# A change to a kernel

A Trainium2 kernel in raw Bass. Each change is traced through the code before it is run; then its result is given, and at the end why.

## The inputs

From the reference program:

~~~python
D_MODEL = 1024
BATCH = 1
SEQ = 512
DEPTH = 2
GRID_W = 64
CTX_LEN = 256
N_EVEN = (DEPTH + 1) // 2
N_ODD = DEPTH // 2
EPS = 1e-6
ROPE_BASE = 10000.0
RET_HEADS = 4
RET_DK = 128
RET_DV = 128
RET_CHUNK = 128
RET_QK = RET_HEADS * RET_DK
RET_VW = RET_HEADS * RET_DV
LRU_WIDTH = 512
LRU_BLOCKS = 8
LRU_BLOCK = LRU_WIDTH // LRU_BLOCKS
LRU_CONV = 4
LRU_C = 8.0
AB_SPLITS = (RET_QK, 2 * RET_QK, 2 * RET_QK + RET_VW, 2 * RET_QK + 2 * RET_VW,
             2 * RET_QK + 2 * RET_VW + LRU_WIDTH)
AB_IN = 2 * RET_QK + 2 * RET_VW + 2 * LRU_WIDTH
AB_MIX = RET_VW + LRU_WIDTH
MLA_HEADS = 16
MLA_NOPE = 64
MLA_ROPE = 32
MLA_V = 64
MLA_Q_RANK = 384
MLA_KV_RANK = 256
MLA_IN = MLA_Q_RANK + MLA_KV_RANK + MLA_ROPE
MLA_Q_BLOCK = 128
MLA_SCALE = (MLA_NOPE + MLA_ROPE) ** -0.5
MOE_GROUPS = 4
MOE_PER_GROUP = 8
MOE_EXPERTS = MOE_GROUPS * MOE_PER_GROUP
MOE_TOPK = 2
MOE_HIDDEN = 512
MOE_BLOCK = 128
kernel_name = 'hybrid_retention_rglru_mla_hmoe_dit'
~~~

The reference program's inputs, by name, type and shape:

~~~text
x: float32 [1, 512, 1024]
c: float32 [1, 1024]
ctx: float32 [1, 256, 1024]
c_ctx: float32 [1024]
ada_w: float32 [2, 1024, 6144]
ada_b: float32 [2, 6144]
norm_g: float32 [2, 2, 1024]
ab_w_in: float32 [1, 1024, 3072]
ab_w_out: float32 [1, 1024, 1024]
ret_decay_logit: float32 [1, 2, 4]
lru_conv_w: float32 [1, 4, 512]
lru_conv_b: float32 [1, 512]
lru_gate_w: float32 [1, 2, 2, 8, 64, 64]
lru_gate_b: float32 [1, 2, 2, 512]
lru_lambda: float32 [1, 2, 512]
mla_w_in: float32 [1, 1024, 672]
mla_q_norm_g: float32 [1, 384]
mla_kv_norm_g: float32 [1, 256]
mla_w_uq: float32 [1, 384, 1536]
mla_w_ukv: float32 [1, 256, 2048]
mla_w_out: float32 [1, 1024, 1024]
moe_group_w: float32 [2, 1024, 4]
moe_group_b: float32 [2, 4]
moe_expert_w: float32 [2, 1024, 32]
moe_expert_b: float32 [2, 32]
moe_w_gate: float32 [2, 32, 1024, 512]
moe_w_up: float32 [2, 32, 1024, 512]
moe_w_down: float32 [2, 32, 512, 1024]
final_norm_g: float32 [1024]
~~~

## The kernel

This version passes the check below. Parts that the changes do not touch are left out, as marked.

~~~python
import math
from contextlib import ExitStack
import numpy as np
import concourse.bass as bass
from concourse import mybir
F32 = mybir.dt.float32
I32 = mybir.dt.int32
ALU = mybir.AluOpType
ACT = mybir.ActivationFunctionType
AX = mybir.AxisListType.X
P = 128
DM = 1024
SEQ = 512
CTX = 256
TOK = CTX + SEQ
DEPTH = 2
KD = DM // P
CT = CTX // P
NT = TOK // P
EPS = 1e-6
ROPE_BASE = 10000.0
GRID_W = 64
RH, RD = 4, 128
LW = 512
LT = LW // P
LB = 64
# ... lines 27 to 32 left out
G, EPG = 4, 8
E = G * EPG
HID = 512
HT_N = HID // P
CAP = P
ROUTES = G + E
BLOCKS = E + 2 * NT - 1
NONE = 4096
class Chain:
    def __init__(self, eng, sem, base=0):
        self.eng, self.sem, self.n = eng, sem, base
    def __call__(self, ins):
        self.n += 1
        ins.then_inc(self.sem, 1)
        self.eng.wait_ge(self.sem, self.n)
class Scope:
    def __init__(self, nc, tag):
        self.nc, self.tag, self.stack, self.sems = nc, tag, ExitStack(), []
# ... lines 51 to 58 left out
    def sb(self, name, shape, dt=F32, side=None):
        return self.stack.enter_context(self.nc.sbuf_tensor(f"{self.tag}_{name}", shape, dt, side=side))
    def ps(self, name, shape, dt=F32):
        return self.stack.enter_context(self.nc.psum_tensor(f"{self.tag}_{name}", shape, dt))
    def sem(self, name):
        self.sems.append(self.nc.alloc_semaphore(f"{self.tag}_{name}"))
        return self.sems[-1]
# ... lines 66 to 68 left out
    V = nc.vector
# ... lines 70 to 75 left out
def constants(nc, c):
    with Scope(nc, "const") as s:
        zeroed, made = s.sem("zeroed"), s.sem("made")
        block = s.block()
        @block.gpsimd
        def _(pool):
            nc.gpsimd.memset(c.ident[:], 0.0).then_inc(zeroed, 1)
            nc.gpsimd.memset(c.ones[:], 1.0).then_inc(zeroed, 1)
            pool.wait_ge(zeroed, 2)
            nc.gpsimd.affine_select(out=c.ident[:], in_=c.ident[:], compare_op=ALU.not_equal, fill=1.0,
                                    base=0, pattern=[[-1, P]], channel_multiplier=1).then_inc(made, 1)
            nc.gpsimd.affine_select(out=c.before[:], in_=c.ones[:], compare_op=ALU.is_gt, fill=0.0,
                                    base=0, pattern=[[1, P]], channel_multiplier=-1).then_inc(made, 1)
            pool.wait_ge(made, 2)
def carve(space):
    used = [0]
    def piece(_name, shape):
        size = math.prod(shape[1:])
        part = space[:, used[0]:used[0] + size]
# ... lines 95 to 99 left out
        return part
    return piece
class RowNorm:
    def __init__(self, nc, c, a, s, t0, x_ready, sb):
        self.nc, self.c, self.a, self.t0, self.x_ready, self.T = nc, c, a, t0, x_ready, NT - t0
        T = self.T
        self.g = sb("ng", [P, DM])
        self.junk = sb("njunk", [P, DM])
        self.ms, self.root, self.rstd, self.tmp = (s.sb(n, [P, T]) for n in ("nms", "nroot", "nrstd", "ntmp"))
        self.eps = s.sb("neps", [P, 1])
        self.g_ready, self.eps_set, self.sq_done, self.root_done = (
            s.sem(n) for n in ("norm_g_ready", "norm_eps_set", "norm_sq_done", "norm_root_done"))
    def square(self, act, t):
        nc, col = self.nc, slice(t, t + 1)
        if t == 0:
            act.wait_ge(self.eps_set, 1)
        self.x_ready(act, t)
        nc.scalar.activation(self.junk[:], self.c.X[:, self.t0 + t, :], ACT.Square,
                             accum_out=self.ms[:, col]).then_inc(self.sq_done, 1)
        act.wait_ge(self.sq_done, t + 1)
        nc.scalar.activation(self.root[:, col], self.ms[:, col], ACT.Sqrt, scale=1.0 / DM,
                             bias=self.eps[:]).then_inc(self.root_done, 1)
    def inverse(self, dve, link, t):
# ... lines 123 to 214 stand in the diff
        act.wait_ge(self.tr_done, 2 * t + 1)
        self.nc.scalar.copy(self.hT[:, 0:4, self.columns(t)], self.tp[0][:]).then_inc(self.ev_act, 1)
    def second_half(self, dve, t):
        if t >= self.ring:
# ... lines 219 to 224 stand in the diff
    link(V.tensor_tensor(tmp, rstd, rstd, ALU.mult))
    link(V.tensor_tensor(tmp, tmp, ms, ALU.mult))
    link(V.tensor_scalar(tmp, tmp, -0.5, 1.5, ALU.mult, ALU.add))
    link(V.tensor_tensor(rstd, rstd, tmp, ALU.mult))
PADL, PADR = CONV // 2, (CONV - 1) // 2
U_CTX = PADL
U_LAT = PADL + CTX + PADR + PADL
U_LEN = U_LAT + SEQ + PADR
def load_rows(eng, c, a, ready):
    for t in range(NT):
        rows = a["ctx"][0, t * P:(t + 1) * P, :] if t < CT else a["x"][0, (t - CT) * P:(t - CT + 1) * P, :]
        eng.dma_start(c.X[:, t, :], rows).then_inc(ready[t], 16)
def ab_project(nc, c, a, k, hT, rows, u, yT, space, gw, rest):
    with Scope(nc, "abp") as s:
        S = 2
# ... lines 240 to 243 left out
        NC = NW + LT
        NB = NC + 4 * LT
# ... lines 246 to 254 left out
        R, I = ([RI[:, (2 * n + i) * TOK:(2 * n + i + 1) * TOK] for i in range(2)] for n in range(2))
# ... lines 256 to 260 left out
        part = carve(rest)
# ... lines 262 to 267 left out
        PER = ROUNDS // DEPTH
# ... lines 269 to 277 left out
        bias0, bias = gt[:, 0:512], part("bias", [P, 512])
        craw = s.sb("craw", [P, 2, KD])
        sT = s.sb("sT", [P, KD, 32])
        scale, shift = s.sb("scale", [P, 2, KD]), s.sb("shift", [P, 2, KD])
        eps = s.sb("eps", [P, 1])
        ms, root, rstd, tmp = (s.sb(n, [P, NT]) for n in ("ms", "root", "rstd", "tmp"))
        ps = [s.ps(f"ps{i}", [P, 512]) for i in range(RB)]
# ... lines 285 to 307 left out
        block = s.block()
# ... lines 309 to 323 left out
        def ada_columns(r):
            l, part = divmod(r, PER)
# ... lines 326 to 328 left out
        def load_bias(eng, r, buf, ready):
            l, cols = ada_columns(r)
            for st in range(2):
                eng.dma_start(bias_rows(buf, st), a["ada_b"][l, cols].rearrange("(j n) -> j n", n=512)).then_inc(ready, 16)
        @block.sync
        def _(sp):
# ... lines 335 to 338 left out
            def ada_chunk(r, kk, buf, ready):
                l, cols = ada_columns(r)
                sp.dma_start(buf, a["ada_w"][l, :, cols].rearrange("(p k) n -> p k n", k=KD)[:, kk, :]).then_inc(ready, 16)
# ... lines 342 to 344 left out
            def clear_slots(b):
                lo = 0 if b >= E else P // 8
                sp.dma_start(c.ys[b * P + lo:(b + 1) * P, :].rearrange("p (a n) -> p a n", a=4),
                             zero[lo:, None, :].to_broadcast([P - lo, 4, DM // 4])).then_inc(z_stored, 16)
# ... lines 349 to 365 left out
            for i in range(len(groups)):
# ... lines 367 to 371 left out
                for n in range(len(ADA_AT)):
                    if ADA_AT[n] == i:
# ... lines 374 to 377 left out
                        if n % KD == KD - 1:
                            r = 1 + n // KD
                            l, cols = ada_columns(r)
# ... lines 381 to 658 left out
    def __init__(self, sync, early, gpsimd, vector, scalar, done):
        self.sync, self.early, self.gpsimd, self.vector, self.scalar, self.done = sync, early, gpsimd, vector, scalar, done
def small_tables(nc, a, k, s, lam, take, dm):
# ... lines 662 to 667 left out
        s.sem(n) for n in ("ready", "io", "e_in", "e_out", "tchain", "lg_ready", "xi_done", "dm_done", "dcols"))
# ... lines 669 to 689 left out
        link = Chain(dve, chain)
        V = nc.vector
# ... lines 692 to 709 left out
        link(V.scalar_tensor_tensor(out=k.sp[:], in0=acc[:], scalar=2.0, in1=z[:], op0=ALU.mult, op1=ALU.add))
# ... lines 711 to 718 left out
    def scalar(act):
# ... lines 720 to 724 left out
        for d in range(2):
            for h in range(RH):
                lg = k.lg[:, d * RH + h:d * RH + h + 1]
# ... lines 728 to 730 left out
def retention(nc, c, a, k, rows, qT, kT, w, w_ready, ms):
    ORDER = (list(range(NT)), list(range(CT))[::-1] + list(range(CT, NT))[::-1])
    with Scope(nc, "ret") as s:
        vz = [s.sb(f"vz{d}", [P, RH, RD]) for d in range(2)]
        st = s.sb("st", [P, 2, NT, RH, RD])
# ... lines 736 to 745 left out
        block = s.block()
        q_t, k_t, v_t = rows[:, 0], rows[:, 1], rows[:, 2]
        @block.sync
        def _(sp):
            sp.dma_start(w, a["ab_w_out"][0].rearrange("(k p) n -> p k n", p=P)).then_inc(w_ready, 16)
            load_rows(sp, c, a, [c.x_ready] * NT)
        @block.gpsimd
        def _(pool):
            for n in range(NT - 1):
                for d in range(2):
# ... lines 756 to 758 left out
                    nc.gpsimd.tensor_tensor(vz[d][:], v_t[:, t].rearrange("p (h e) -> p h e", h=RH),
                                            k.zeta[:, d, :, None].to_broadcast([P, RH, RD]), ALU.mult).then_inc(vz_done, 1)
# ... lines 761 to 820 left out
        def _(dve):
            link = Chain(dve, chain)
            V = nc.vector
            def sum_squares(t):
                dve.wait_ge(squared, t + 1)
                V.tensor_reduce(ms[:, t * RH:(t + 1) * RH], rows[:, 1, t].rearrange("p (h e) -> p h e", e=RD),
                                AX, ALU.add).then_inc(tail, 1)
            for n in range(NT - 1):
                for d in range(2):
# ... lines 830 to 833 left out
                    else:
                        dve.wait_ge(st_done, 2 * n)
                        link(V.tensor_tensor(st[:, d, nxt], st[:, d, t],
                                             k.dec[:, d, :, None].to_broadcast([P, RH, RD]), ALU.mult))
# ... lines 838 to 850 left out
def ab_output(nc, c, a, room, rows, yT, w, w_ready, ms, ew):
    with Scope(nc, "abo") as s:
        rT = rows[:, 2].rearrange("p t n -> p (t n)").rearrange("p (h n) -> p h n", h=RH)
        sg = rows[:, 3]
        used = carve(rows[:, 0:2].rearrange("p a t n -> p (a t n)"))
        tmp = [used(f"tmp{i}", [P, 512]) for i in range(2)]
        root, rstd, tm = (s.sb(n, [P, NT * RH]) for n in ("root", "rstd", "tm"))
        tp = [s.ps(f"tp{i}", [P, RH, P]) for i in range(2)]
        ps = [s.ps(f"ps{i}", [P, 512]) for i in range(4)]
# ... lines 860 to 886 stand in the diff
        @block.scalar
        def _(act):
            act.wait_ge(norm.eps_set, 1)
            nc.scalar.activation(root[:], ms[:], ACT.Sqrt, scale=1.0 / RD, bias=norm.eps[:]).then_inc(root_done, 1)
# ... lines 891 to 903 stand in the diff
            V = nc.vector
            V.memset(norm.eps[:], EPS).then_inc(norm.eps_set, 1)
            dve.wait_ge(root_done, 1)
            rms_rows(V, link, rstd[:], root[:], ms[:], tm[:], RD)
            for t in range(NT):
                link(V.tensor_tensor(ret[:, t].rearrange("p (h e) -> p h e", e=RD),
# ... lines 910 to 931 stand in the diff
                t, half = divmod(n, 2)
                if n >= 4:
                    pe.wait_ge(x_done, n - 3)
                for j in range(RH, KD):
                    nc.tensor.matmul(ps[n % 4][:], yT[:, j - RH, t * P:(t + 1) * P], w[:, j, half * 512:(half + 1) * 512],
                                     start=(j == RH), stop=False)
            def retained(n):
                t, half = divmod(n, 2)
                pe.wait_ge(tr_ev, t + 1)
                for j in range(RH):
# ... lines 942 to 947 stand in the diff
            for t in range(NT):
                pe.wait_ge(r_done, t + 1)
                if t >= 2:
                    pe.wait_ge(tr_ev, t - 1)
                for h in range(RH):
# ... lines 953 to 979 stand in the diff
                     .to_broadcast([P, DM])).then_inc(ready, 16)
PIECE = KD * HID
HOME_ROWS, HOME_W, HOME_Y = 4 * NT * QK, KD * DM, LT * TOK
def ab_layer(nc, c, a, k, home, room):
    with Scope(nc, "ab") as s:
        rows = home[:, 0:HOME_ROWS].rearrange("p (a t n) -> p a t n", a=4, t=NT)
        space = home[:, HOME_ROWS:HOME_ROWS + HOME_W]
        at_y = HOME_ROWS + HOME_W
        yT = home[:, at_y:at_y + HOME_Y].rearrange("p (c n) -> p c n", c=LT)
        gw = home[:, at_y + HOME_Y:].rearrange("p (d c n) -> p d c n", d=2, c=LT)
        with Scope(nc, "abh") as s2:
            u = s2.sb("u", [P, LT, U_LEN])
            ab_project(nc, c, a, k, c.hT, rows, u, yT, space, gw, room[:, k.tables:])
# ... lines 993 to 995 left out
        qT, kT = c.hT[:, 0:RH, :], c.hT[:, RH:2 * RH, :]
        retention(nc, c, a, k, rows, qT, kT, w, w_ready, ms)
        pieces = [home[:, i * PIECE:(i + 1) * PIECE] for i in range(6)]
        ew = ExpertWeights(nc, a, 0, [("g", 0), ("u", 0), ("d", 0)],
# ... lines 1000 to 1003 left out
def mla_inputs(nc, c, a, hT, k):
    L = NT - CT
# ... lines 1006 to 1008 left out
    with Scope(nc, "mlain") as s:
# ... lines 1010 to 1017 left out
        NK = NT
        ms, root, rstd, tmp = (s.sb(n, [P, NK + L]) for n in ("ms", "root", "rstd", "tmp"))
        eps = s.sb("eps", [P, 1])
        cs = s.sb("cs", [P, 2, L, ROPE // 2])
        ps = [s.ps(f"ps{i}", [P, 512]) for i in range(RB)]
        tp = [s.ps(f"tp{i}", [P, 4, P]) for i in range(2)]
        g_ready, mm, sq, root_done, chain, pchain, rows_done, tr, tr_ev, set_, rot, kr_done = (s.sem(n) for n in (
            "g_ready", "mm", "sq", "root_done", "chain", "pchain", "rows_done", "tr", "tr_ev", "set", "rot", "kr_done"))
        evs = [s.sem("ev_act"), s.sem("ev_dve")]
        block = s.block()
# ... lines 1028 to 1035 left out
        def evicted(eng, i):
            eng.wait_ge(evs[i % 2], i // 2 + 1)
# ... lines 1038 to 1050 left out
        def _(sp):
            sp.dma_start(g[:, 0:QR // P], a["mla_q_norm_g"][0].rearrange("(c p) -> p c", p=P),
                         allow_slow_non_contiguous=True).then_inc(g_ready, 16)
            sp.dma_start(g[:, QR // P:], a["mla_kv_norm_g"][0].rearrange("(c p) -> p c", p=P),
                         allow_slow_non_contiguous=True).then_inc(g_ready, 16)
            sp.dma_start(cs[:], a["mla_cs"]).then_inc(g_ready, 16)
            sp.dma_start(k.wkv[:], a["mla_w_ukv"][0].rearrange("(k p) n -> p k n", p=P)).then_inc(k.heads_ready, 16)
            sp.dma_start(k.wq[:], a["mla_w_uq"][0].rearrange("(k p) n -> p k n", p=P)).then_inc(k.heads_ready, 16)
        @block.gpsimd
        def _(pool):
            pool.wait_ge(tr_ev, NT)
# ... lines 1062 to 1080 left out
        def _(pe):
# ... lines 1082 to 1110 left out
            def turned(n, columns):
# ... lines 1112 to 1131 left out
        def _(act):
# ... lines 1133 to 1136 left out
            def square(n, rows, width):
                nc.scalar.activation(junk[:, 0:width], rows, ACT.Square, accum_out=ms[:, n:n + 1]).then_inc(sq, 1)
                act.wait_ge(sq, n + 1)
# ... lines 1140 to 1158 left out
        def _(dve):
# ... lines 1160 to 1166 left out
            def inverse(n, lo, hi, width):
                cols = slice(lo, hi)
                dve.wait_ge(root_done, n)
                rms_rows(V, link, rstd[:, cols], root[:, cols], ms[:, cols], tmp[:, cols], width)
# ... lines 1171 to 1206 left out
def attention(nc, c, a, k):
    L = NT - CT
# ... lines 1209 to 1215 left out
    with Scope(nc, "att") as s:
# ... lines 1217 to 1223 left out
        tp = [s.ps(f"tp{i}", [P, 3, P]) for i in range(2)]
        pv = [s.ps(f"pv{i}", [P, 512]) for i in range(2)]
        sc_done, mx, ex, inv_done, scaled, tr, ev_a, ev_d, pv_done, o_done = (
            s.sem(n) for n in ("sc_done", "mx", "ex", "inv_done", "scaled", "tr", "ev_a", "ev_d", "pv_done", "o_done"))
        block = s.block()
        def place(n):
# ... lines 1230 to 1232 left out
        def _(sp):
            sp.dma_start(k.wo[:], a["mla_w_out"][0].rearrange("(k p) n -> p k n", p=P)).then_inc(k.wo_ready, 16)
            load_gates(sp, c, k.gate, k.gate_ready, 1, 0, 1)
            sp.wait_ge(k.gate_ready, 16)
        @block.tensor
        def _(pe):
# ... lines 1239 to 1262 left out
            for n in range(N):
                if n + 2 < N:
                    scores(n + 2)
                pe.wait_ge(scaled, n + 1)
# ... lines 1267 to 1278 left out
        def _(act):
            def evict(n):
# ... lines 1281 to 1283 left out
                nc.scalar.copy(place(n)[:, 0:3, :], tp[0][:]).then_inc(ev_a, 1)
# ... lines 1285 to 1302 left out
        def _(dve):
# ... lines 1304 to 1310 left out
            def scale(n):
                i = slice(n % R, n % R + 1)
                dve.wait_ge(ex, n + 1)
                V.reciprocal(inv[:, i], tot[:, i]).then_inc(inv_done, 1)
                dve.wait_ge(inv_done, n + 1)
                V.tensor_scalar(pr[n % R], pr[n % R], inv[:, i], None, ALU.mult).then_inc(scaled, 1)
            def evict(n):
# ... lines 1318 to 1320 left out
                V.tensor_copy(place(n)[:, 3:6, :], tp[1][:]).then_inc(ev_d, 1)
            maximum(0)
            for n in range(N):
                if n + 1 < N:
                    maximum(n + 1)
                scale(n)
                if n >= 1:
                    evict(n - 1)
            evict(N - 1)
def mla_output(nc, c, a, k, ew):
    L = NT - CT
    with Scope(nc, "mlao") as s:
        w = k.wo
        oT = k.QT[:, 0:KD, :]
        tmp = [k.cqT[:, i, :] for i in range(2)]
# ... lines 1336 to 1356 stand in the diff
                if n >= 4:
                    pe.wait_ge(x_done, n - 3)
                for j in range(KD):
# ... lines 1360 to 1396 stand in the diff
    k.KT = k.held.sb("KT", [P, AH, TOK], side="right")
    k.cqT = s.sb("cqT", [P, QR // P, SEQ])
    k.ckT = s.sb("ckT", [P, KVR // P, TOK])
    k.V = k.held.sb("V", [P, NT, AH * VD], side="right")
    IN = QR + KVR + ROPE
    k.w_in = k.V[:].rearrange("p t n -> p (t n)")[:, 0:KD * IN].rearrange("p (k n) -> p k n", k=KD)
    k.kv = k.cqT[:].rearrange("p c n -> p (c n)").rearrange("p (t n) -> p t n", t=NT)
    k.kr = s.sb("kr", [P, NT, ROPE])
# ... lines 1405 to 1408 left out
def mla_layer(nc, c, a, k):
    L = NT - CT
    with Scope(nc, "mlak") as s:
        k.gate = s.sb("gate", [P, 1, DM])
        k.gate_ready, k.heads_ready, k.wo_ready = (s.sem(n) for n in ("gate_ready", "heads_ready", "wo_ready"))
        k.q = c.hT[:].rearrange("p k n -> p (k n)").rearrange("p (t n) -> p t n", t=L)
        k.QT = s.sb("QT", [P, AH, L * P])
# ... lines 1416 to 1419 left out
        with Scope(nc, "mlawo") as s1:
# ... lines 1421 to 1423 left out
            ew = ExpertWeights(nc, a, 1, [("g", 0), ("u", 0), ("d", 0), ("g", 1)])
            mla_output(nc, c, a, k, ew)
    return ew
class Routing:
    def __init__(self, gpsimd, tensor, vector, listed):
        self.gpsimd, self.tensor, self.vector, self.listed = gpsimd, tensor, vector, listed
def routing(nc, c, layer, t0, r, s, take, take_low, banks):
    T = NT - t0
    OVB = T * 2 - 1
    STEPS = T - 1
    NB = E + OVB
# ... lines 1435 to 1456 left out
    lps = banks[2][:, 0:NB]
    io_ready, limit_set, m_done, pos_done, chain, hots_done, list_done, listed = (
        s.sem(n) for n in ("io_ready", "limit_set", "m_done", "pos_done", "rchain", "hots_done", "list_done", "listed"))
    def gpsimd(pool):
        def index(out, pattern, base, mult=0):
# ... lines 1462 to 1473 left out
    def tensor(pe):
# ... lines 1475 to 1478 left out
        pe.wait_ge(m_done, 1)
# ... lines 1480 to 1482 left out
        nc.tensor.matmul(cps, c.ones[:], both, start=True, stop=True).then_inc(pos_done, 1)
# ... lines 1484 to 1490 left out
    def vector(dve):
        link = Chain(dve, chain)
        V = nc.vector
# ... lines 1494 to 1507 left out
        link(V.scalar_tensor_tensor(out=e8[3], in0=e8[1], scalar=-1e30, in1=e8[0], op0=ALU.mult, op1=ALU.add))
# ... lines 1509 to 1512 left out
        V.tensor_tensor(both.rearrange("p t e -> p (t e)"), pick[:, 0, :], pick[:, 1, :], ALU.add).then_inc(m_done, 1)
# ... lines 1514 to 1532 left out
        link(V.scalar_tensor_tensor(out=starts, in0=starts, scalar=float(E - 1), in1=ioE,
                                    op0=ALU.add, op1=ALU.subtract))
        of_expert(starts, start)
        link(V.scalar_tensor_tensor(out=blk, in0=nb, scalar=0.0, in1=start, op0=ALU.is_gt, op1=ALU.mult))
# ... lines 1537 to 1544 left out
        link(V.scalar_tensor_tensor(out=row, in0=nb, scalar=-float(CAP), in1=pos, op0=ALU.mult, op1=ALU.add))
# ... lines 1546 to 1549 left out
        link(V.scalar_tensor_tensor(out=r.slot[:, 0:2 * T], in0=blk, scalar=float(CAP), in1=row,
                                    op0=ALU.mult, op1=ALU.add))
# ... lines 1552 to 1562 left out
class ExpertWeights:
    def __init__(self, nc, a, layer, early, freed=(), late=None, y_space=None):
        self.a, self.layer, self.early, self.freed, self.late, self.y_space = a, layer, early, freed, late, y_space
        self.scope = Scope(nc, f"moew{layer}").__enter__()
        self.buf = {}
        self.gu_ready = [self.scope.sem(f"gu_ready{i}") for i in range(SLOTS)]
        self.d_ready = [self.scope.sem(f"d_ready{i}") for i in range(SLOTS)]
        self.h_stored = [self.scope.sem(f"h_stored{i}") for i in range(2)]
        self.place(early)
        for kind, q, space in (*freed, *([late] if late else [])):
            self.buf[kind, q] = space.rearrange("p (k n) -> p k n", k=HT_N if kind == "d" else KD)
    def place(self, pieces):
        for kind, q in pieces:
            shape = [P, HT_N, DM] if kind == "d" else [P, KD, HID]
# ... lines 1577 to 1603 left out
    def __init__(self, sync, gpsimd, tensor, scalar, vector):
        self.sync, self.gpsimd, self.tensor, self.scalar, self.vector = sync, gpsimd, tensor, scalar, vector
def further_blocks(nc, c, a, layer, t0, r, s, buf, before):
    T = NT - t0
    OVB = T * 2 - 1
    wg, wu, wd, idx, spare, xg, xT, sg, h, hT, y, xps, gps, ups, hps, yps = buf
    w_ready, idx_done, x_ready, xtr, xt, gu, sg_done, h_done, htr, ht, down, y_done, stored = (
        s.sem(n) for n in ("m_w_ready", "m_idx_done", "m_x_ready", "m_xtr", "m_xt", "m_gu", "m_sg_done", "m_h_done",
                           "m_htr", "m_ht", "m_down", "m_y_done", "m_stored"))
# ... lines 1613 to 1695 left out
    def __init__(self, weights, rows, stores):
        self.weights, self.rows, self.stores = weights, rows, stores
def experts(nc, c, a, layer, t0, r, w):
    with Scope(nc, f"exp{layer}") as s:
        S = len(w.g)
# ... lines 1701 to 1706 left out
        spare = s.sb("spare", [1, 1])
# ... lines 1708 to 1713 left out
        hT = take("hT", [P, HT_N, P])
# ... lines 1715 to 1722 left out
        x_ready = [s.sem(f"x_ready{i}") for i in range(S)]
# ... lines 1724 to 1738 left out
        block = s.block()
# ... lines 1740 to 1936 left out
                def store(rows):
                    act.wait_ge(y_act, n + 2)
                    act.wait_ge(y_dve, n + 2)
                    act.dma_start(ys[bass.ds(n, 1), 0:rows].rearrange("o p n -> (o p) n"), y[q][0:rows, :]).then_inc(y_free[q], 16)
# ... lines 1941 to 2023 left out
def combine(nc, c, a, layer, t0, r, prefetch=None):
    T = NT - t0
# ... lines 2026 to 2029 left out
        weighed, x_done, chain = s.sem("weighed"), s.sem("x_done"), s.sem("chain")
        gate = s.sb("gate", [P, 1 if t0 else 2, DM])
# ... lines 2032 to 2035 left out
        norm = FinalNorm(nc, c, a, s, t0, tile_done)
        block = s.block()
        @block.sync
        def _(sp):
            load_gates(sp, c, gate, gate_ready, layer, 1, 1 if t0 else 2)
            sp.wait_ge(got[0], 32)
            norm.load(sp)
            if prefetch:
                prefetch(sp)
            norm.store(sp)
# ... lines 2046 to 2098 left out
        def _(pe):
            for t in range(T):
                norm.transpose(pe, t)
def combine_into_mla(nc, c, a, r, m):
    T = NT
    layer = 0
# ... lines 2105 to 2108 left out
        gate = s.sb("gate", [P, 2, DM])
# ... lines 2110 to 2112 left out
        cols = s.sb("cols", [P, 5, KD])
        tp = [s.ps(f"tp{i}", [P, 4, P]) for i in range(4)]
# ... lines 2115 to 2121 left out
        norm = RowNorm(nc, c, a, s, 0, lambda eng, t: eng.wait_ge(x_done, t + 1), s.sb)
        block = s.block()
        @block.sync
        def _(sp):
            for st in range(2):
                sp.dma_start(laid[2 * st * KD:(2 * st + 2) * KD, :],
                             c.mods[st, 1, 0:2 * DM].rearrange("(k p) -> k p", p=P)).then_inc(laid_ready, 16)
            sp.dma_start(laid[4 * KD:, :], a["norm_g"][1, 0].rearrange("(k p) -> k p", p=P)).then_inc(laid_ready, 16)
            load_gates(sp, c, gate, gate_ready, layer, 1, 2)
            sp.wait_ge(got[0], 32)
            load_w_in(sp, a, m)
# ... lines 2133 to 2199 left out
            def inverse(t):
                col = slice(t, t + 1)
                dve.wait_ge(norm.root_done, t + 1)
                V.reciprocal(norm.rstd[:, col], norm.root[:, col]).then_inc(inverted, 1)
# ... lines 2204 to 2283 left out
    def __init__(self, nc, c, a, s, t0, x_ready):
        super().__init__(nc, c, a, s, t0, x_ready, s.sb)
        self.o = s.sb("o", [P, self.T, DM])
        self.o_done, self.stored = s.sem("o_done"), s.sem("stored")
# ... lines 2288 to 2290 left out
    def store(self, sp):
        for t in range(self.T):
            sp.wait_ge(self.o_done, t + 1)
            sp.dma_start(self.c.out[0, t * P:(t + 1) * P, :], self.o[:, t, :]).then_inc(self.stored, 16)
        sp.wait_ge(self.stored, 16 * self.T)
    def prepare(self, dve):
        self.nc.vector.memset(self.eps[:], EPS).then_inc(self.eps_set, 1)
        dve.wait_ge(self.g_ready, 16)
    def scale(self, dve, link, t):
        self.inverse(dve, link, t)
        self.nc.vector.scalar_tensor_tensor(out=self.o[:, t, :], in0=self.c.X[:, self.t0 + t, :],
                                            scalar=self.rstd[:, t:t + 1], in1=self.g[:],
                                            op0=ALU.mult, op1=ALU.mult).then_inc(self.o_done, 1)
    def shift(self, pool, t):
        pass
    transpose = first_half = shift
    def second_half(self, eng, t, copy):
        pass
# ... lines 2309 to 2311 left out
    c.mods = nc.dram_tensor("mods", (2, DEPTH, 6 * DM), F32, kind="Internal").ap()
    c.h_rows = nc.dram_tensor("h_rows", (TOK, DM), F32, kind="Internal").ap()
# ... lines 2314 to 2316 left out
        c.X = s.sb("X", [P, NT, DM])
        c.hT = s.sb("hT", [P, KD, TOK])
        c.lg = s.sb("lg", [P, NT, ROUTES])
        c.ident, c.ones, c.before = (s.sb(n, [P, P]) for n in ("ident", "ones", "before"))
        c.x_ready = s.sem("x_ready")
# ... lines 2322 to 2328 left out
                k.sp = s1.sb("sp", [P, 2 * RH + 2 * LT])
                k.lg = s1.sb("lg", [P, 2 * RH])
# ... lines 2331 to 2375 left out
~~~

## The check

Each version is built for the chip and then run in the instruction-level simulator with its race detector on. The run must end, and the outputs must be finite and agree with the reference within bounds. A version can fail by a data race, a semaphore race, a deadlock, NaN or inf, wrong values, a read of memory that it has not written, or a refusal by the build. The simulator fills memory that was never written with NaN and refuses most reads of bytes that still belong to an earlier tile.

## Change 1, to the kernel above

~~~diff
--- before.py
+++ after.py
@@ -123,92 +123,100 @@
         col = slice(t, t + 1)
         dve.wait_ge(self.root_done, t + 1)
         refined_rsqrt(self.nc, link, self.rstd[:, col], self.root[:, col], self.ms[:, col], self.tmp[:, col])
-class NormModulate(RowNorm):
-    def __init__(self, nc, c, a, s, layer, sub, t0, x_ready, h_out, h_stored, sb, logits, hT, ring):
-        super().__init__(nc, c, a, s, t0, x_ready, sb)
+class NormRoute(RowNorm):
+    def __init__(self, nc, c, a, s, layer, sub, t0, x_half, h_out, h_stored, sb, logits, side, hT, ring):
+        super().__init__(nc, c, a, s, t0, lambda eng, t: x_half(eng, 2 * t + 1), sb)
         self.layer, self.sub, self.h_out, self.h_stored, self.hT, self.ring = layer, sub, h_out, h_stored, hT, ring
         self.HB = len(h_stored)
         self.streams = range(1 if t0 else 2)
-        self.mb = sb("nmb", [P, len(self.streams), 2, DM])
+        S = len(self.streams)
+        self.mb = sb("nmb", [P, S, 2, DM])
         self.h = sb("nh", [P, self.HB, DM])
         self.tp = [s.ps(f"ntp{i}", [P, 4, P]) for i in range(2)]
-        self.lps = logits
+        self.lps, self.bps = logits, side[:, 0:S * ROUTES]
         self.rw = sb("nrw", [P, KD, ROUTES])
         self.rb = sb("nrb", [P, ROUTES])
-        self.rw_ready, self.lg_done, self.lg_out = (s.sem(n) for n in ("rw_ready", "lg_done", "lg_out"))
+        self.rows_w = sb("nrows_w", [P, KD, ROUTES])
+        self.cols = sb("ncols", [P, S, KD])
+        self.part = sb("npart", [P, S, ROUTES])
+        self.bias = sb("nbias", [P, S, ROUTES])
         self.m_ready, self.m_done, self.scaled, self.h_done, self.tr_done, self.ev_act, self.ev_dve = (
             s.sem(n) for n in ("norm_m_ready", "norm_m_done", "norm_scaled", "norm_h_done", "norm_tr_done", "norm_ev_act", "norm_ev_dve"))
+        self.rw_ready, self.lg_done, self.lg_out, self.part_done, self.bias_sum, self.bias_done, self.cols_ready = (
+            s.sem(n) for n in ("rw_ready", "lg_done", "lg_out", "part_done", "bias_sum", "bias_done", "cols_ready"))
+    def stream(self, t):
+        return 1 if self.t0 + t < CT else 0
     def columns(self, t):
         return slice(t % self.ring * P, (t % self.ring + 1) * P)
     def load(self, sp):
-        self.load_gains(sp)
-        self.load_shift_scale(sp)
-    def load_gains(self, sp):
-        sp.dma_start(self.g[:], self.a["norm_g"][self.layer, self.sub:self.sub + 1, :]
+        a, layer = self.a, self.layer
+        sp.dma_start(self.g[:], a["norm_g"][layer, self.sub:self.sub + 1, :]
                      .to_broadcast([P, DM])).then_inc(self.g_ready, 16)
-    def load_shift_scale(self, sp):
         for st in self.streams:
             sp.dma_start(self.mb[:, st].rearrange("p r n -> p (r n)"),
-                         self.c.mods[st, self.layer:self.layer + 1, self.sub * 3 * DM:(self.sub * 3 + 2) * DM]
+                         self.c.mods[st, layer:layer + 1, self.sub * 3 * DM:(self.sub * 3 + 2) * DM]
                          .to_broadcast([P, 2 * DM])).then_inc(self.m_ready, 16)
-    def load_router(self, sp):
-        a, layer = self.a, self.layer
-        sp.dma_start(self.rw[:, :, 0:G], a["moe_group_w"][layer].rearrange("(k p) n -> p k n", p=P)).then_inc(self.rw_ready, 16)
-        sp.dma_start(self.rw[:, :, G:], a["moe_expert_w"][layer].rearrange("(k p) n -> p k n", p=P)).then_inc(self.rw_ready, 16)
-        sp.dma_start(self.rb[:, 0:G], a["moe_group_b"][layer:layer + 1, :].to_broadcast([P, G])).then_inc(self.rw_ready, 16)
-        sp.dma_start(self.rb[:, G:], a["moe_expert_b"][layer:layer + 1, :].to_broadcast([P, E])).then_inc(self.rw_ready, 16)
-    def logits(self, pe, t):
-        if t == 0:
-            pe.wait_ge(self.rw_ready, 64)
-        pe.wait_ge(self.ev_act, t + 1)
-        pe.wait_ge(self.ev_dve, t + 1)
-        for k in range(KD):
-            last = self.nc.tensor.matmul(self.lps[:, t, :], self.hT[:, k, self.columns(t)], self.rw[:, k, :],
-                                         start=(k == 0), stop=(k == KD - 1))
-        last.then_inc(self.lg_done, 1)
-    def logits_out(self, dve):
+        for st in self.streams:
+            sp.dma_start(self.cols[:, st], self.c.mods[st, layer, self.sub * 3 * DM:(self.sub * 3 + 1) * DM]
+                         .rearrange("(p k) -> p k", k=KD)).then_inc(self.cols_ready, 16)
+        for part, name in ((slice(0, G), "moe_group"), (slice(G, ROUTES), "moe_expert")):
+            n = part.stop - part.start
+            sp.dma_start(self.rw[:, :, part], a[name + "_w"][layer].rearrange("(k p) n -> p k n", p=P)).then_inc(self.rw_ready, 16)
+            sp.dma_start(self.rows_w[:, :, part], a[name + "_w"][layer].rearrange("(p k) n -> p k n", k=KD)).then_inc(self.cols_ready, 16)
+            sp.dma_start(self.rb[:, part], a[name + "_b"][layer:layer + 1, :].to_broadcast([P, n])).then_inc(self.rw_ready, 16)
+    def prepare(self, dve, link, eps=True):
+        V = self.nc.vector
+        S = len(self.streams)
+        if eps:
+            V.memset(self.eps[:], EPS).then_inc(self.eps_set, 1)
+        dve.wait_ge(self.g_ready, 16)
+        dve.wait_ge(self.m_ready, 16 * S)
+        for st in self.streams:
+            V.scalar_tensor_tensor(out=self.mb[:, st, 1, :], in0=self.mb[:, st, 1, :], scalar=1.0,
+                                   in1=self.g[:], op0=ALU.add, op1=ALU.mult).then_inc(self.m_done, 1)
+        dve.wait_ge(self.cols_ready, 16 * (S + 2))
+        for st in self.streams:
+            product = self.hT[:, :, 0:ROUTES]
+            link(V.tensor_tensor(product, self.rows_w[:], self.cols[:, st, :, None].to_broadcast([P, KD, ROUTES]), ALU.mult))
+            last = V.tensor_reduce(self.part[:, st, :], product.rearrange("p k n -> p n k"), AX, ALU.add)
+            link(last) if st + 1 < S else last.then_inc(self.part_done, 1)
+        dve.wait_ge(self.m_done, S)
+    def spread_bias(self, pe):
+        pe.wait_ge(self.part_done, 1)
+        self.nc.tensor.matmul(self.bps, self.c.ones[:], self.part[:].rearrange("p s n -> p (s n)"),
+                              start=True, stop=True).then_inc(self.bias_sum, 1)
+    def take_bias(self, dve):
+        S = len(self.streams)
+        dve.wait_ge(self.bias_sum, 1)
         dve.wait_ge(self.rw_ready, 64)
-        dve.wait_ge(self.lg_done, self.T)
-        self.nc.vector.tensor_tensor(self.c.lg[:, 0:self.T, :], self.lps,
-                                     self.rb[:, None, :].to_broadcast([P, self.T, ROUTES]), ALU.add).then_inc(self.lg_out, 1)
+        self.nc.vector.tensor_tensor(self.bias[:], self.bps.rearrange("p (s n) -> p s n", s=S),
+                                     self.rb[:, None, :].to_broadcast([P, S, ROUTES]), ALU.add).then_inc(self.bias_done, 1)
+    def scale(self, dve, t, half):
+        cols = slice(half * 512, (half + 1) * 512)
+        if half == 0 and t >= self.HB:
+            dve.wait_ge(self.h_stored[t % self.HB], 16 * (t // self.HB))
+        if half == 0 and t == 0:
+            dve.wait_ge(self.part_done, 1)
+        self.nc.vector.tensor_tensor(self.h[:, t % self.HB, cols], self.c.X[:, self.t0 + t, cols],
+                                     self.mb[:, self.stream(t), 1, cols], ALU.mult).then_inc(self.scaled, 1)
+    def shift(self, dve, t):
+        dve.wait_ge(self.tr_done, 2 * t + 2)
+        self.nc.vector.scalar_tensor_tensor(out=self.h[:, t % self.HB, :], in0=self.h[:, t % self.HB, :],
+                                            scalar=self.rstd[:, t:t + 1], in1=self.mb[:, self.stream(t), 0, :],
+                                            op0=ALU.mult, op1=ALU.add).then_inc(self.h_done, 1)
     def store(self, eng, t):
         eng.wait_ge(self.h_done, t + 1)
         eng.dma_start(self.h_out[(self.t0 + t) * P:(self.t0 + t + 1) * P, :],
                       self.h[:, t % self.HB, :]).then_inc(self.h_stored[t % self.HB], 16)
-    def prepare(self, dve, eps=True):
-        V = self.nc.vector
-        if eps:
-            V.memset(self.eps[:], EPS).then_inc(self.eps_set, 1)
-        dve.wait_ge(self.g_ready, 16)
-        dve.wait_ge(self.m_ready, 16 * len(self.streams))
-        for st in self.streams:
-            V.scalar_tensor_tensor(out=self.mb[:, st, 1, :], in0=self.mb[:, st, 1, :], scalar=1.0,
-                                   in1=self.g[:], op0=ALU.add, op1=ALU.mult).then_inc(self.m_done, 1)
-        dve.wait_ge(self.m_done, len(self.streams))
-    def scale(self, dve, link, t):
-        self.inverse(dve, link, t)
-        st = 1 if self.t0 + t < CT else 0
-        if t >= self.HB:
-            dve.wait_ge(self.tr_done, 2 * (t - self.HB) + 2)
-            dve.wait_ge(self.h_stored[t % self.HB], 16 * (t // self.HB))
-        self.nc.vector.scalar_tensor_tensor(out=self.h[:, t % self.HB, :], in0=self.c.X[:, self.t0 + t, :],
-                                            scalar=self.rstd[:, t:t + 1], in1=self.mb[:, st, 1, :],
-                                            op0=ALU.mult, op1=ALU.mult).then_inc(self.scaled, 1)
-    def shift(self, pool, t):
-        st = 1 if self.t0 + t < CT else 0
-        pool.wait_ge(self.scaled, t + 1)
-        h = self.h[:, t % self.HB, :]
-        self.nc.gpsimd.tensor_add(h, h, self.mb[:, st, 0, :]).then_inc(self.h_done, 1)
-    def transpose(self, pe, t):
-        pe.wait_ge(self.h_done, t + 1)
-        for half in range(2):
-            if t >= 1:
-                pe.wait_ge(self.ev_dve if half else self.ev_act, t)
-            for j in range(4):
-                k = 4 * half + j
-                last = self.nc.tensor.transpose(self.tp[half][:, j, :], self.h[:, t % self.HB, k * P:(k + 1) * P],
-                                                self.c.ident[:])
-            last.then_inc(self.tr_done, 1)
+    def transpose(self, pe, t, half):
+        pe.wait_ge(self.scaled, 2 * t + half + 1)
+        if t >= 1:
+            pe.wait_ge(self.ev_dve if half else self.ev_act, t)
+        for j in range(4):
+            k = 4 * half + j
+            last = self.nc.tensor.transpose(self.tp[half][:, j, :], self.h[:, t % self.HB, k * P:(k + 1) * P],
+                                            self.c.ident[:])
+        last.then_inc(self.tr_done, 1)
     def first_half(self, act, t):
         if t >= self.ring:
             act.wait_ge(self.lg_done, t - self.ring + 1)
@@ -219,6 +227,54 @@
             dve.wait_ge(self.lg_done, t - self.ring + 1)
         dve.wait_ge(self.tr_done, 2 * t + 2)
         self.nc.vector.tensor_copy(self.hT[:, 4:8, self.columns(t)], self.tp[1][:]).then_inc(self.ev_dve, 1)
+    def logits(self, pe, t):
+        if t == 0:
+            pe.wait_ge(self.rw_ready, 64)
+        else:
+            pe.wait_ge(self.lg_out, t)
+        pe.wait_ge(self.ev_act, t + 1)
+        pe.wait_ge(self.ev_dve, t + 1)
+        for k in range(KD):
+            last = self.nc.tensor.matmul(self.lps[:, t, :], self.hT[:, k, self.columns(t)], self.rw[:, k, :],
+                                         start=(k == 0), stop=(k == KD - 1))
+        last.then_inc(self.lg_done, 1)
+    def logits_out(self, dve, t):
+        if t == 0:
+            dve.wait_ge(self.bias_done, 1)
+        dve.wait_ge(self.lg_done, t + 1)
+        self.nc.vector.scalar_tensor_tensor(out=self.c.lg[:, t, :], in0=self.lps[:, t, :], scalar=self.rstd[:, t:t + 1],
+                                            in1=self.bias[:, self.stream(t), :], op0=ALU.mult, op1=ALU.add).then_inc(self.lg_out, 1)
+def mixer_out(norm, dve, link, add):
+    T = norm.T
+    for t in range(T):
+        for half in range(2):
+            add(t, half)
+            norm.scale(dve, t, half)
+            if t >= 1 and half == (0 if t + 1 == T else 1):
+                norm.second_half(dve, t - 1)
+                norm.inverse(dve, link, t - 1)
+                norm.shift(dve, t - 1)
+                if t == 1:
+                    norm.take_bias(dve)
+                if t >= 2:
+                    norm.logits_out(dve, t - 2)
+    norm.second_half(dve, T - 1)
+    norm.inverse(dve, link, T - 1)
+    norm.logits_out(dve, T - 2)
+    norm.logits_out(dve, T - 1)
+    norm.shift(dve, T - 1)
+def mixer_squares(norm, act, store):
+    T = norm.T
+    for t in range(T):
+        if t >= 1 and t + 1 == T:
+            norm.first_half(act, t - 1)
+            store(act, t - 1)
+        norm.square(act, t)
+        if t >= 1 and t + 1 < T:
+            norm.first_half(act, t - 1)
+            store(act, t - 1)
+    norm.first_half(act, T - 1)
+    store(act, T - 1)
 def rms_rows(V, link, rstd, root, ms, tmp, width):
     link(V.reciprocal(rstd, root))
     link(V.tensor_scalar(ms, ms, 1.0 / width, EPS, ALU.mult, ALU.add))
@@ -860,27 +916,28 @@
         chain, root_done, r_done, tr, tr_ev, mm, x_done, gate_ready = (
             s.sem(n) for n in ("chain", "root_done", "r_done", "tr", "tr_ev", "mm", "x_done", "gate_ready"))
         logits = tp[0][:].rearrange("p h n -> p (h n)")[:, 0:NT * ROUTES].rearrange("p (t n) -> p t n", t=NT)
+        side = tp[1][:].rearrange("p h n -> p (h n)")
         place = carve(room)
         gate = place("gate", [P, 2, DM])
         HR = 2
         turned = carve(c.hT[:].rearrange("p k n -> p (k n)"))
         hT = turned("hT", [P, KD, HR * P])
-        homes = {"njunk": used, "nh": used, "nrw": place, "nrb": place, "nmb": turned}
+        homes = {"njunk": used, "nh": used, "nmb": turned}
+        homes.update({name: place for name in ("nrw", "nrb", "nrows_w", "ncols", "npart", "nbias")})
         def home(name, shape):
             if name == "ng":
                 return rows[:, 1].rearrange("p t n -> p (t n)")[:, NT * QK - DM:]
             if name == "nmb":
                 return turned(name, [P, math.prod(shape[1:])]).rearrange("p (s r n) -> p s r n", s=2, r=2)
             return homes[name](name, shape)
-        norm = NormModulate(nc, c, a, s, 0, 1, 0, lambda eng, t: eng.wait_ge(x_done, 2 * t + 2), c.h_rows,
-                            ew.h_stored, home, logits, hT, HR)
+        norm = NormRoute(nc, c, a, s, 0, 1, 0, lambda eng, n: eng.wait_ge(x_done, n + 1), c.h_rows,
+                         ew.h_stored, home, logits, side, hT, HR)
         block = s.block()
         ret = rows[:, 0]
         @block.sync
         def _(sp):
             load_gates(sp, c, gate, gate_ready, 0, 0, 2)
             norm.load(sp)
-            norm.load_router(sp)
             ew.load_early(sp)
             sp.wait_ge(mm, 2 * NT)
             ew.load_freed(sp)
@@ -891,13 +948,7 @@
             for t in range(NT):
                 act.wait_ge(tr, t + 1)
                 nc.scalar.copy(rT[:, :, t * P:(t + 1) * P], tp[t % 2][:]).then_inc(tr_ev, 1)
-            for t in range(NT):
-                norm.square(act, t)
-                if t >= 1:
-                    norm.store(act, t - 1)
-                    norm.first_half(act, t - 1)
-            norm.store(act, NT - 1)
-            norm.first_half(act, NT - 1)
+            mixer_squares(norm, act, norm.store)
         @block.vector
         def _(dve):
             link = Chain(dve, chain)
@@ -910,22 +961,10 @@
                                      ret[:, t].rearrange("p (h e) -> p h e", e=RD),
                                      rstd[:, t * RH:(t + 1) * RH, None].to_broadcast([P, RH, RD]), ALU.mult))
                 V.tensor_tensor(ret[:, t], ret[:, t], sg[:, t], ALU.mult).then_inc(r_done, 1)
-            norm.prepare(dve, eps=False)
+            norm.prepare(dve, link, eps=False)
             dve.wait_ge(c.x_ready, 16 * NT)
             dve.wait_ge(gate_ready, 32)
-            for t in range(NT):
-                if t >= 1:
-                    norm.scale(dve, link, t - 1)
-                add_gated(nc, dve, link, c, gate, t, 0, ps, tmp, mm, x_done)
-                if t >= 1:
-                    norm.second_half(dve, t - 1)
-            norm.scale(dve, link, NT - 1)
-            norm.second_half(dve, NT - 1)
-            norm.logits_out(dve)
-        @block.gpsimd
-        def _(pool):
-            for t in range(NT):
-                norm.shift(pool, t)
+            mixer_out(norm, dve, link, lambda t, half: add_gated(nc, dve, link, c, gate, t, half, 0, ps, tmp, mm, x_done))
         @block.tensor
         def _(pe):
             def recurrent(n):
@@ -942,6 +981,15 @@
                     last = nc.tensor.matmul(ps[n % 4][:], rT[:, j, t * P:(t + 1) * P], w[:, j, half * 512:(half + 1) * 512],
                                             start=False, stop=(j == RH - 1))
                 last.then_inc(mm, 1)
+            def turned_over(t):
+                if t >= 1:
+                    for half in range(2):
+                        norm.transpose(pe, t - 1, half)
+                if t == 1:
+                    pe.wait_ge(tr_ev, NT)
+                    norm.spread_bias(pe)
+                if t >= 2:
+                    norm.logits(pe, t - 2)
             pe.wait_ge(w_ready, 16)
             for n in range(4):
                 recurrent(n)
@@ -953,27 +1001,27 @@
                     last = nc.tensor.transpose(tp[t % 2][:, h, :], ret[:, t, h * RD:(h + 1) * RD], c.ident[:])
                 last.then_inc(tr, 1)
             for t in range(NT):
+                last = t + 1 == NT
                 for n in (2 * t, 2 * t + 1):
                     if n >= 4:
                         recurrent(n)
+                    if last and n % 2:
+                        turned_over(t)
                     retained(n)
-                if t >= 1:
-                    norm.transpose(pe, t - 1)
-                if t == 2:
-                    pe.wait_ge(tr_ev, NT)
-                if t >= 2:
-                    norm.logits(pe, t - 2)
+                if not last:
+                    turned_over(t)
+            norm.transpose(pe, NT - 1, 0)
             norm.logits(pe, NT - 2)
-            norm.transpose(pe, NT - 1)
+            norm.transpose(pe, NT - 1, 1)
             norm.logits(pe, NT - 1)
-def add_gated(nc, dve, link, c, gate, t, t0, ps, tmp, mm, x_done):
+def add_gated(nc, dve, link, c, gate, t, half, t0, ps, tmp, mm, x_done):
     st = 1 if t0 + t < CT else 0
-    for half in range(2):
-        n = 2 * t + half
-        cols = slice(half * 512, (half + 1) * 512)
-        dve.wait_ge(mm, n + 1)
-        link(nc.vector.tensor_tensor(tmp[n % 2][:], ps[n % len(ps)][:], gate[:, st, cols], ALU.mult))
-        nc.vector.tensor_tensor(c.X[:, t0 + t, cols], c.X[:, t0 + t, cols], tmp[n % 2][:], ALU.add).then_inc(x_done, 1)
+    n = 2 * t + half
+    cols = slice(half * 512, (half + 1) * 512)
+    dve.wait_ge(mm, n + 1)
+    link(nc.vector.tensor_tensor(tmp[n % 2][:], ps[n % len(ps)][:], gate[:, st, cols], ALU.mult))
+    nc.vector.tensor_tensor(c.X[:, t0 + t, cols], c.X[:, t0 + t, cols], tmp[n % 2][:], ALU.add).then_inc(x_done, 1)
+    dve.wait_ge(x_done, n + 1)
 def load_gates(sp, c, gate, ready, layer, sub, streams):
     for st in range(streams):
         sp.dma_start(gate[:, st], c.mods[st, layer:layer + 1, (sub * 3 + 2) * DM:(sub * 3 + 3) * DM]
@@ -1336,21 +1384,28 @@
         ps = [s.ps(f"ps{i}", [P, 512]) for i in range(4)]
         mm, x_done, chain = (s.sem(n) for n in ("mm", "x_done", "chain"))
         logits = s.ps("logits", [P, L, ROUTES])[:]
+        side = s.ps("side", [P, ROUTES])[:]
         spare = carve(k.QT[:, AH // 2:].rearrange("p h n -> p (h n)"))
-        norm = NormModulate(nc, c, a, s, 1, 1, CT, lambda eng, t: eng.wait_ge(x_done, 2 * t + 2), c.h_rows,
-                            ew.h_stored,
-                            lambda name, shape: spare(name, shape) if name in ("nmb", "nh") else s.sb(name, shape),
-                            logits, c.hT, L)
+        norm = NormRoute(nc, c, a, s, 1, 1, CT, lambda eng, n: eng.wait_ge(x_done, n + 1), c.h_rows, ew.h_stored,
+                         lambda name, shape: spare(name, shape) if name in ("nmb", "nh") else s.sb(name, shape),
+                         logits, side, c.hT, L)
         block = s.block()
         @block.sync
         def _(sp):
             norm.load(sp)
-            norm.load_router(sp)
             ew.load_early(sp)
             for t in range(L):
                 norm.store(sp, t)
         @block.tensor
         def _(pe):
+            def turned_over(t):
+                if t >= 1:
+                    for e in range(2):
+                        norm.transpose(pe, t - 1, e)
+                if t == 1:
+                    norm.spread_bias(pe)
+                if t >= 2:
+                    norm.logits(pe, t - 2)
             pe.wait_ge(k.wo_ready, 16)
             for n in range(2 * L):
                 t, half = divmod(n, 2)
@@ -1360,37 +1415,20 @@
                     last = nc.tensor.matmul(ps[n % 4][:], oT[:, j, t * P:(t + 1) * P], w[:, j, half * 512:(half + 1) * 512],
                                             start=(j == 0), stop=(j == KD - 1))
                 last.then_inc(mm, 1)
-                if half and t >= 1:
-                    norm.transpose(pe, t - 1)
-                if half and t >= 2:
-                    norm.logits(pe, t - 2)
+                if half == (0 if t + 1 == L else 1):
+                    turned_over(t)
+            norm.transpose(pe, L - 1, 0)
             norm.logits(pe, L - 2)
-            norm.transpose(pe, L - 1)
+            norm.transpose(pe, L - 1, 1)
             norm.logits(pe, L - 1)
         @block.scalar
         def _(act):
-            for t in range(L):
-                norm.square(act, t)
-                if t >= 1:
-                    norm.first_half(act, t - 1)
-            norm.first_half(act, L - 1)
+            mixer_squares(norm, act, lambda act, t: None)
         @block.vector
         def _(dve):
             link = Chain(dve, chain)
-            norm.prepare(dve)
-            for t in range(L):
-                if t >= 1:
-                    norm.scale(dve, link, t - 1)
-                add_gated(nc, dve, link, c, k.gate, t, CT, ps, tmp, mm, x_done)
-                if t >= 1:
-                    norm.second_half(dve, t - 1)
-            norm.scale(dve, link, L - 1)
-            norm.second_half(dve, L - 1)
-            norm.logits_out(dve)
-        @block.gpsimd
-        def _(pool):
-            for t in range(L):
-                norm.shift(pool, t)
+            norm.prepare(dve, link)
+            mixer_out(norm, dve, link, lambda t, half: add_gated(nc, dve, link, c, k.gate, t, half, CT, ps, tmp, mm, x_done))
 def mla_buffers(s):
     k = Box()
     k.held = Scope(s.nc, "mlakv").__enter__()
~~~

### Trace

1. The diff in order.
   - `NormModulate` becomes `NormRoute`, with new buffers `nrows_w`, `ncols`, `npart`, `nbias`, the PSUM view `bps`, and semaphores `part_done`, `bias_sum`, `bias_done`, `cols_ready`.
   - `load` absorbs the router loads. `prepare` forms partial bias products in `hT`. `spread_bias` and `take_bias` are added.
   - `scale` works per half without rstd. `shift` moves to Vector and runs in place. `transpose` takes a half. `logits` and `logits_out` run per tile.
   - `mixer_out` and `mixer_squares` are new orders for Vector and Scalar.
   - `ab_output` adds `side` on `tp[1]`, adds homes for the new buffers, drops the gpsimd block and adds `turned_over`.
   - `add_gated` handles one half and waits on `x_done`.
   - `mla_output` gets a `side` bank and the same orders.

2. Algebra. Before, the logits were `(X*m*rstd + shift) @ rw + rb`. Now they are `rstd * (X*m @ rw) + bias`, with bias = shift @ rw + rb. `cols` and `rows_w` both use "(p k)", so partition p, index k is row 8p+k in each. The multiply and the reduce over k give `part[p, st, n]`, and the all-ones matmul sums the partitions into every row. The values agree up to fp32 rounding.

3. Counts. `cols_ready` receives S + 2 DMAs and the wait is `16 * (S + 2)`: 64 for S=2, 48 for S=1. `rw_ready` receives two `rw` and two `rb` loads, which is 64. `m_ready` is 16·S. Each wait needs the full total, so the Trainium skill's DMA warning about partial counts on a shared semaphore has nothing to act on.

4. Space of the carved views. `c.hT` holds 8·768 = 6144 floats; the ring takes 8·256 = 2048 and `nmb` takes 4096, exactly 6144. `used` has 6144: `tmp` 0:1024, then `njunk` and `nh` up to 4096, with `ng` at 5120:6144. `place` grows by 288+16+72+72 = 448 floats; the size of `room` is in lines left out, so no total is formed. In MLA, `spare` is 8·512 = 4096 for `nmb` 2048 and `nh` 2048. The SBUF growth in MLA is about 1.5 KiB.

5. PSUM. abo has `tp` 2, `ps` 4, `ntp` 2 = 8 banks. mlao has `ps` 4, `logits`, `side`, `ntp` 2 = 8. Both fit. Can `bps` on `tp[1]` meet Scalar's `rT` copies? `turned_over(1)` has `pe.wait_ge(tr_ev, NT)` before `spread_bias`, so all six copies are finished, and logits in `tp[0]` come later still.

6. Does the product scratch collide with the first eviction? Product occupies `hT[:, :, 0:36]`, inside `columns(0)`. Scalar's `first_half(0)` waits for `tr_done` 1, PE waits for `scaled` 1, and `scale(0,0)` has `dve.wait_ge(self.part_done, 1)`. The last reduce is therefore complete. For S=2 the first reduce is linked, so the second multiply does not overwrite a live product.

7. Does `nh` or `tmp` overwrite `ret` too early? `ret` is floats 0:3072 of the same area. PE issues all six transposes of `ret` before `retained(0)`, and Vector's first write of `tmp` follows `mm` ≥ 1. The skill's TensorE page states that matmuls complete in program order, so those reads have ended.

8. In-place `h`. `scale(t, half)` writes the halves; PE waits for `2*t+half+1`. `shift(t)` waits for `tr_done` 2t+2, after PE has read both halves, which also carries the same-engine read-after-write. `scale(2,0)` waits for `h_stored[0]` 16, so store(0) has read slot 0, and shift(0) already waited for the transposes. `scale(5,0)` waits for 32 on slot 1: stores 1 and 3.

9. Same-engine reads on Vector. `scale` reads X just written by `add_gated`, which now ends with `dve.wait_ge(x_done, n + 1)`. `shift` reads rstd after `inverse`, whose links each wait. `logits_out` reads bias after `bias_done` 1. `prepare` ends on `m_done` S before `mb` is read.

10. ab order, first trips (T=6). Vector t=0: add and scale twice. t=1: adds need `mm` 3 and 4, both issued before `turned_over(1)`; then `second_half(0)` needs `tr_done` 2, inverse(0) needs `root_done` 1, and `take_bias` needs `bias_sum`. PE gives `tr_done` 2 and `bias_sum` after `scaled` 1 and 2 and `part_done`, and Scalar's square(0) gives `root_done` 1. Scalar does square(1), first_half(0), then store(0) on `h_done` 1. No circle.

11. Middle trip t=3. PE transpose(2,·) needs `scaled` 5 and 6 and `ev` 2, supplied by trip 2. logits(1) needs `lg_out` 1, given by logits_out(0) in trip 2. first_half(2) and second_half(2) need `lg_done` 1. logits_out(1) then needs `lg_done` 2. Satisfied.

12. Last trip t=5. PE: retained(10) gives `mm` 11, recurrent(11) needs `x_done` 8, then transpose(4,·) needs `scaled` 10 and `ev` 4, and logits(3) needs `lg_out` 3. Trip 3 gives `x_done` 8, and trip 4 gives the rest. Vector at half 0: add, scale, second_half(4) (`lg_done` 3, `tr_done` 10), shift(4), logits_out(3) (`lg_done` 4). PE retained(11) gives `mm` 12. Scalar runs first_half(4) and store(4) on `h_done` 5 before square(5), and shift(4) needs only `root_done` 5 from square(4). Tail: transpose(5,0) needs `ev_act` 5, logits(4) `lg_out` 4, transpose(5,1) `scaled` 12, and logits(5) needs `lg_out` 5, which logits_out(4) gives before Vector waits for `lg_done` 6.

13. Between recurrent(11) and retained(11) other matmuls now run. They target `ntp` and `tp[0]`, not `ps[3]`, so the open accumulation's bits, cleared per bank according to the skill's PSUM page, survive.

14. Logits bank. PE's logits(t) waits for `lg_out` t, so Vector's read of column group t-1 is over before PE writes the same bank; Vector waits for `lg_done` t+1. The `ntp` banks are guarded by `ev_act`/`ev_dve`.

15. MLA, L=4. PE calls `turned_over(3)` after `mm` 7; transpose(2,·) needs `scaled` 6 from trip 2, and Vector at t=3 half 0 needs `mm` 7 and `tr_done` 6. sync stores on `h_done`. logits(1) needs `lg_out` 1 from trip 2. Ring 4 adds no wait. `stream(t)` is 0 and S=1, so `side` of 36 columns suffices.

16. Operand legality. `logits_out` and `take_bias` each take one PSUM input on Vector; the rest is fp32 SBUF. Gpsimd leaves no missing waiter, since `h_done` now comes from Vector.

17. Weighing. No fault was found. The riskiest new access is the product scratch in `hT`, closed by the `part_done` wait in `scale`; next is the late `turned_over` order, which steps 12 and 15 close. What remains is the unseen size of `room` and of SBUF. The forecast is that the version passes.

Verdict before the run: it passes the check (chance of passing: 83 in 100).

### Result

The version passed the check. It also gave the right result on a Trainium2 chip.

## Why change 1 passed

A near version failed with a data race:

~~~text
RaceCondition: Single-core race (core 0)
READ(home_pieces) without proper synchronization with prior op WRITE(home_pieces) which is DVE instruction #251, but this READ is only synchronized with DVE instructions through #244.
Prior Instruction I-2412 : DVE TensorTensor wait:S[abo_chain]>=14 out=[dt.float32@home_pieces_set+2048:[[24576, 128], [1, 288]]] in=[dt.float32@home_room_set+2372:[[3072, 128], [1, 288]], dt.float32@home_room_set+2668:[[3072, 128], [1, 8], [0, 36]]] op=AluOpType.mult  update:S[abo_chain]++1
[cut]
~~~

From that version to this one:

~~~diff
--- before.py
+++ after.py
@@ -177,5 +177,5 @@
         dve.wait_ge(self.cols_ready, 16 * (S + 2))
         for st in self.streams:
-            product = self.h[:, 0, 0:KD * ROUTES].rearrange("p (k n) -> p k n", k=KD)
+            product = self.hT[:, :, 0:ROUTES]
             link(V.tensor_tensor(product, self.rows_w[:], self.cols[:, st, :, None].to_broadcast([P, KD, ROUTES]), ALU.mult))
             last = V.tensor_reduce(self.part[:, st, :], product.rearrange("p k n -> p n k"), AX, ALU.add)
~~~

The weakest place is the scratch for the bias product. `norm.prepare` follows the `r_done` loop on Vector with no wait for PE's transposes of `ret`, so the scratch must avoid `ret`.

The near version put it in `self.h[:, 0, ...]`. In `ab_output`, `nh` is carved from `used` after `tmp` (1024) and `njunk` (1024), so it starts at 2048. `ret[:, 4]` is 2048:2560 of the same space, and the message's write is `home_pieces_set+2048`, 288 long. Its `abo_chain>=14` is 6 links in `rms_rows`, 6 in the `ret` loop, and the first product and reduce, so #251 is the second stream's product. Counting back without waits, #244 is the multiply that raises `r_done` to 5. The reader is cut; likely it is PE's transpose of `ret[:, 4]`, ordered only by `r_done`.

`product = self.hT[:, :, 0:ROUTES]` moves the scratch to the ring part of `c.hT` (its first 2048 floats; `nmb` takes the rest), which no printed `ab_output` instruction of another engine touches before the evictions. `scale` then waits for `part_done`, so PE's first `norm.transpose`, and with it Scalar's `first_half(0)`, comes after the last reduce. Later writes of `tmp` and `nh` into `ret` follow `mm`, issued after the `ret` transposes.

The deciding rule comes from the message and code: with no barrier between, a reused region needs a wait covering its old readers on other engines. `r_done` runs from Vector to PE only.

The trace in hindsight. Steps 6 and 7 decided it. Step 6 clears the scratch against the first eviction, and step 7 clears `nh` and `tmp` against `ret` through `mm`. Neither remarks that `prepare` runs before that `mm` wait, which is why the scratch's location matters.

Step 12 is false where it says "shift(4) needs only root_done 5": `shift` itself waits `self.tr_done, 2 * t + 2`, which is 10. The order still holds, because PE reaches 10 from `scaled` 10.

Step 4 left the size of `room` open; the pass settles that it fits. Step 9's "whose links each wait" rests on the left-out body of `refined_rsqrt`.

To carry over. When a change adds an early temporary write into a carved, shared region, compute its offset and check that every earlier reader on another engine is waited for before that write, not merely before the region's later uses.
